# A change to a kernel

A Trainium2 kernel in raw Bass. Each change is traced through the code before it is run; then its result is given, and at the end why.

## The inputs

From the reference program:

~~~python
D_MODEL = 1024
BATCH = 1
SEQ = 1024
DEPTH = 1
N_MIXERS = 2
POOL_EXPAND = 2
D_POOL = POOL_EXPAND * D_MODEL
POOL_WINDOWS = (2, 4, 8, 16)
N_POOL_GROUPS = len(POOL_WINDOWS)
POOL_GROUP = D_POOL // N_POOL_GROUPS
HEAD_DIM = 64
N_HEADS = D_MODEL // HEAD_DIM
N_KV = 4
HPG = N_HEADS // N_KV
D_ATT = N_HEADS * HEAD_DIM
D_KV = N_KV * HEAD_DIM
N_BRANCH = 3
CMP_BLOCK = 32
CMP_STRIDE = 16
CMP_HIDDEN = 4 * HEAD_DIM
SEL_BLOCK = 64
SEL_TOPN = 8
WINDOW = 256
Q_BLOCK = 64
NSA_SPLITS = (D_ATT, D_KV, D_KV, D_KV, D_KV, D_KV, D_KV, D_ATT, N_BRANCH * N_HEADS)
NSA_VALUE_SLOTS = (2, 4, 6)
D_NSA_IN = sum(NSA_SPLITS)
N_POOL_LAYERS = (DEPTH + N_MIXERS - 1) // N_MIXERS
N_NSA_LAYERS = DEPTH // N_MIXERS
DN_ALPHA = (2.0 * DEPTH) ** 0.25
DN_BETA = (8.0 * DEPTH) ** -0.25
LN_EPS = 1e-5
NEG_INF = -1e30
FORCE_SCORE = 1e9
DEPTH_2 = 2
GRID_W = 64
CTX_LEN = 256
N_HEADS_2 = D_MODEL // HEAD_DIM
A_KV_HEADS = 4
A_GROUPS = N_HEADS_2 // A_KV_HEADS
A_WINDOW = 128
A_BLOCK = 128
def setup_inputs(seed=0):
    out = dict(first_inputs(seed))
    for name, value in second_inputs(seed + 1).items():
        if name != "x":
            out[name + "_2"] = value
    return out
def setup_inputs(seed=0):
    import zlib
    import numpy as np
    out = dict(_drawn_inputs(seed))
    spreads = {}
    factors = {'ln_b': 2.734,
     'pool_scale': 79.561,
     'b_ada_2': 8.0,
     'a_sink_2': 44.691,
     'b_rel_bias_2': 4.474,
     'ctx_2': 2.864}
    for name, (base, spread) in spreads.items():
        noise = np.random.default_rng([zlib.crc32(name.encode()), seed]).standard_normal(out[name].shape)
        drawn = base * np.exp(spread * noise) if base else spread * noise
        out[name] = __import__('jax').numpy.asarray(drawn.astype(out[name].dtype))
    for name, factor in factors.items():
        out[name] = (out[name] * factor).astype(out[name].dtype)
    return out
~~~

## The kernel

This version passes the check below. Parts that the changes do not touch are left out, as marked.

~~~python
from contextlib import ExitStack
import numpy as np
import concourse.bass as bass
from concourse import mybir
F32 = mybir.dt.float32
F32R = mybir.dt.float32r
ALU = mybir.AluOpType
ACT = mybir.ActivationFunctionType
P = 128
D = 1024
S = 1024
C = 256
TC = S + C
KT = D // P
HALF = 512
UNIT = KT * P
HD = 64
HEADS = 16
PAIRS = HEADS // 2
Q_SCALE = HD ** -0.5
LN_EPS = 1e-5
ALPHA_1 = 2.0 ** 0.25
ALPHA_2 = 4.0 ** 0.25
MASKED = -1e30
NO_MAX = 3e38
SLOTS = 4
GROUPS = 4
# ... lines 28 to 33 left out
ADA_UNITS = 48
# ... lines 35 to 39 left out
A_CHUNK = GROUPS * L1_CHUNKS
AO_CHUNK = A_CHUNK + 20 * 3
B_CHUNK = AO_CHUNK + 8 * 3
# ... lines 43 to 48 stand in the diff
ROWS = S // GRID
B_TILES = 8
B_STEPS = 2 * B_TILES
KEY_COL = (0, 8, 24, 32)
COL_TYPE = (0, 1, 1, 2)
KEY_ROWS, KEY_COLS = 12, 32
LAT_KEYS = KEY_ROWS * KEY_COLS
KEYS = LAT_KEYS + C
# ... lines 57 to 60 left out
LAST_BIAS_USE = ((1, 6), (1, 7), (0, 0), (0, 2), (0, 3), (0, 4))
# ... lines 62 to 64 left out
def free_counts(first_half, l0, n):
    last = {}
# ... lines 67 to 69 left out
class Chain:
    def __init__(self, eng, sem):
        self.eng, self.sem, self.base, self.local, self.at, self.per = eng, sem, 0, 0, 0, 0
    def begin(self, at, per):
        self.base += self.local if self.per == 0 else 0
        self.at, self.per, self.local = at, per, 0
    def end(self, times):
        assert self.local == self.per, (self.local, self.per)
        self.base += self.per * times
        self.at = self.per = self.local = 0
    def __call__(self, ins, alone=None):
        ins.then_inc(self.sem, 1)
        self.local += 1
        wait = self.eng.wait_ge(self.sem, self.at * self.per + (self.base + self.local))
        if alone is not None:
            wait.then_inc(alone, 1)
def build(nc, a):
    ctx = ExitStack()
    sems = {}
    def sem(name):
        sems[name] = ctx.enter_context(nc.semaphore(name))
        return sems[name]
# ... lines 92 to 94 left out
    def sb(name, shape, dt=F32, offset=None):
        size = 4 * int(np.prod(shape[1:]))
        size = (size + 31) // 32 * 32
        where = at[0] if offset is None else offset
        assert where + size <= limit, (name, where + size - limit)
        if offset is None:
            at[0] += size
        return nc.alloc_sbuf_tensor_at(name, shape, dt, offset=where)
# ... lines 103 to 105 left out
    ident = sb("ident", [P, P])
    vecs = sb("vecs", [P, 4 * KT + 16 + ADA_UNITS])
    ln_g1, ln_b1, ln_g2, ln_b2 = (vecs[:, KT * n:KT * (n + 1)] for n in range(4))
    pool_scale = vecs[:, 4 * KT:4 * KT + 16]
    b_ada = vecs[:, 4 * KT + 16:]
    ada = sb("ada", [P, ADA_UNITS, 2])
    par = sb("par", [P, 12, KT])
    sink_neg = sb("sink_neg", [P, HEADS])
    corr = sb("corr", [P, GROUPS, PAD])
    minus_half = sb("minus_half", [P, 1])
# ... lines 116 to 121 stand in the diff
    row_rec = sb("row_rec", [P, SLOTS])
    row_mask = sb("row_mask", [P, 2, KEY_ROWS])
# ... lines 124 to 126 left out
    act_buf = sb("act_buf", [P, KT, TC])
# ... lines 128 to 139 left out
    def gate_tile(n):
        if n < 2:
            return sz01[:, n, :].rearrange("p (a b) -> p a b", b=C)
        return act_buf[:, 4 * (n - 2):4 * (n - 2) + 4, S:TC]
    at[0] = region
# ... lines 145 to 153 stand in the diff
    res = sb("res", [P, 2, TC], offset=after_u)
    def attention_part(x, q_len, v_tiles, slots):
        q_parts = [sb(f"{x}q_parts{h}", [P, q_len], F32R) for h in range(2)]
        k_hi = [sb(f"{x}k_hi{h}", [P, TC], F32R) for h in range(2)]
# ... lines 158 to 172 left out
    bias = sb("bias", [P, 2, 2, KEYS])
# ... lines 174 to 180 left out
    def bank(n, count=1):
        return psum[:, n * HALF:(n + count) * HALF]
    pj = [bank(6), bank(7)]
    ps_score = [bank(0, 2), bank(2, 2)]
    ps_pt = bank(4, 2)
# ... lines 186 to 191 left out
    w_loaded = [sem("w_loaded0"), sem("w_loaded1")]
    w_hi_done, w_split = sem("w_hi_done"), sem("w_split")
    ada_loaded, ada_done = sem("ada_loaded"), sem("ada_done")
    pj_done, pj_free = sem("pj_done"), [sem("pj_free0"), sem("pj_free1")]
    const_loaded, ctx_loaded = sem("const_loaded"), sem("ctx_loaded")
# ... lines 197 to 206 stand in the diff
    v_turned, v_ready = sem("v_turned"), sem("v_ready")
    tab_loaded, bias_ready = sem("tab_loaded"), sem("bias_ready")
    score_done, logit_done, prob_done = sem("score_done"), sem("logit_done"), sem("prob_done")
    rec_done, prob_scaled = sem("rec_done"), sem("prob_scaled")
    pt_done, pt_dve, pt_act = sem("pt_done"), sem("pt_dve"), sem("pt_act")
    pv_done, gated = sem("pv_done"), sem("gated")
    o_hi_done, o_split = sem("o_hi_done"), sem("o_split")
    out_scaled, out_ready = sem("out_scaled"), sem("out_ready")
    out_stored = [sem("out_stored0"), sem("out_stored1")]
    dve_step, pool_step = sem("dve_step"), sem("pool_step")
    dve_waited, pool_waited = sem("dve_waited"), sem("pool_waited")
    block = ctx.enter_context(nc.Block())
    def start_at_one(eng, ready, value, signals):
        for s in signals:
            eng.wait_ge(ready, value).then_inc(s, 1)
    def after(eng, signal, count):
        return eng.wait_ge(signal, count + 1)
# ... lines 224 to 227 left out
    def col(t, n, lo=None, hi=None):
        lo, hi = lo or 0, hi or t.shape[2]
        return t[:, bass.ds(n, 1), lo:hi].rearrange("p a n -> p (a n)")
# ... lines 231 to 256 left out
    def _(sp):
# ... lines 258 to 312 left out
    def _(pool):
        step = Chain(pool, pool_step)
        def loads(turn):
            return 16 * turn + 16
        def split(n, slot, loaded, used=None):
# ... lines 318 to 322 left out
            pool.tensor_tensor(w_lo[:, slot, :], w_raw[:, slot, :], w_hi[:, slot, :].bitcast(F32),
                               ALU.subtract).then_inc(w_split, 1)
# ... lines 325 to 332 left out
        def rstds(first, tiles):
            if first == 0:
                pool.wait_ge(pool_step, 1)
            with pool.Fori(0, tiles // 2) as i:
                for s in range(2):
                    t = 2 * i + (first + s)
                    pool.wait_ge(ln_var, t + 1)
                    if first or s:
                        after(pool, ln_norm, t - 1)
                    pool.tensor_tensor(rstd[:, s:s + 1], var_eps[:, s:s + 1], minus_half[:, :],
                                       ALU.pow).then_inc(ln_rstd, 1)
# ... lines 344 to 350 stand in the diff
                if layer == 0:
                    x = act_buf[:, k, S:TC]
                    ins = pool.tensor_scalar(x, x, ALPHA_2, None, ALU.mult)
                ins.then_inc(res_ready, 1)
# ... lines 355 to 368 left out
        pool.memset(bias[:, :, :, LAT_KEYS:KEYS], 0.0).then_inc(pool_step, 1)
# ... lines 370 to 373 left out
        def bias_tile(j, b):
            half, kind, slot = b // 3, b % 3, b % 2
# ... lines 376 to 378 left out
            for h in range(2):
                back, tile = LAST_BIAS_USE[b]
# ... lines 381 to 387 left out
                pool.tensor_tensor(dst, dst, rm, ALU.add).then_inc(bias_ready, 1)
# ... lines 389 to 399 left out
        with pool.Fori(0, KT // 2 - 1) as i:
            for l in range(2):
                split(2 * i + (BO_UNIT + 2 + l), l, loads(i + (BO_UNIT + 2) // 2),
                      4 * i + (BO_CHUNK + 2 + 2 * l))
        last = S // P + TC // P
        pool.wait_ge(ctx_loaded, 16 * 6)
        with pool.Fori(0, S // P // 2) as i:
# ... lines 407 to 416 stand in the diff
        def product(out, w, x, first, last):
            (wh, wl), (xh, xl) = w, x
            pe.matmul(out, wh, xh, start=first, stop=False)
            pe.matmul(out, wh, xl, start=False, stop=False)
            return pe.matmul(out, wl, xh, start=False, stop=last)
        def project(n, slot, half, l0, x_hi, x_lo, chunks, kts=KT):
            pe.wait_ge(w_split, n + 1)
            l = l0
            for o in range(KT // kts):
                for t0, tn in chunks:
                    after(pe, pj_free[l % 2], half + l // 2)
                    out = pj[l % 2][:, 0:tn]
                    for k in range(kts):
                        w = (o * kts + k) * P
                        mm = product(out, (w_hi[:, slot, w:w + P], w_lo[:, slot, w:w + P]),
                                     (x_hi[:, k, t0:t0 + tn], x_lo[:, k, t0:t0 + tn]), k == 0, k == kts - 1)
                    mm.then_inc(pj_done, 1)
                    l += 1
        start_at_one(pe, x_split, 1, (ln_back, pv_done))
        pe.wait_ge(x_split, KT)
        with pe.Fori(0, GROUPS) as g:
            l = 0
            for u in range(L1_UNITS):
# ... lines 440 to 443 left out
                n, half = g * L1_UNITS + u, g * (L1_CHUNKS // 2)
                if u < 8:
                    project(n, u % 2, half, l, x_hi, x_lo, LAT_CHUNKS)
                    l += 2
# ... lines 448 to 483 stand in the diff
                    pe.wait_ge(v_ready, v_base + (n - 1))
                for i, t in enumerate(tiles):
                    tr = pe.transpose(bank(4 + n % 2)[:, i * P:(i + 1) * P], vt[:, t * P:(t + 1) * P], ident[:, :])
                tr.then_inc(v_turned, 1)
# ... lines 488 to 497 left out
        def attention(h0, p0, steps, scores, width, keys, logits, prob_t, v, free):
            def turn_probs(s):
# ... lines 500 to 503 left out
                for c in range(n):
                    at = c * P if c < dve_tiles(n) else PT_ACT + (c - dve_tiles(n)) * P
                    tr = pe.transpose(ps_pt[:, at:at + P], logits[s % SLOTS][:, c0 + c * P:c0 + (c + 1) * P], ident[:, :])
                tr.then_inc(pt_done, 1)
            def outputs(s):
# ... lines 509 to 515 left out
                r, tiles = slice(h * HD, (h + 1) * HD), keys(p)
# ... lines 517 to 530 left out
        def a_scores(s):
            t, h = s // 2, s % 2
# ... lines 533 to 544 stand in the diff
            with pe.Fori(0, 4) as i:
                half = 3 * i + (c // 2 + 3)
                h0, p0 = i * A_STEPS + 4 * m * A_STEPS, i * A_TILES + 4 * m * A_TILES
                after(pe, gated, p0)
# ... lines 549 to 560 left out
        def output_projection(n, c, chunks, layer):
            pe.wait_ge(o_split, KT * (layer + 1))
            count = 2 * len(chunks)
            with pe.Fori(0, KT // 2) as i:
# ... lines 565 to 571 stand in the diff
            def near(k):
                return k[:, 0:S].rearrange("p (r c) -> p r c", c=GRID)[
                    :, 4 * half:4 * half + KEY_ROWS, KEY_COL[cb]:KEY_COL[cb] + KEY_COLS]
            for c, n, k in ((0, LAT_KEYS, near), (LAT_KEYS, C, lambda k: k[:, S:TC])):
                yield head_scores(h, bq_parts, bk_hi, bk_lo, ps_score[h][:, P + c:P + c + n],
                                  lambda q: q[:, t * P:(t + 1) * P], k)
# ... lines 578 to 589 stand in the diff
            wait_read(free_counts(half, 5, 3))
            v0 = j * VSETS_B + 2 * VSETS_A
# ... lines 592 to 596 left out
            project(n + 3, 1, half, 9, u_hi, u_lo, LAT_CHUNKS[1:])
            for s in range(2, 4):
                score(s, h0, b_scores)
# ... lines 600 to 606 stand in the diff
                 (corr[:, :, :], a["corr"]), (row_mask[:, :, :], a["row_mask"]), (col_mask[:, :, :], a["col_mask"]),
                 (sink_neg[:, :], bass.AP(tensor=a["sink"].tensor, offset=0, ap=[[0, P], [1, HEADS]])),
                 (c_in[:, :, :], bass.AP(tensor=a["c_rows"].tensor, offset=0, ap=[[0, P], [D, 2], [1, D]]))]
        for dst, src in loads:
            act.dma_start(dst, src).then_inc(const_loaded, 16)
# ... lines 612 to 614 left out
        for k in range(KT):
            act.wait_ge(x_loaded[k], 16)
            act.activation(x_hi[:, k, :], act_buf[:, k, 0:S], ACT.Copy).then_inc(x_hi_done, 1)
        act.wait_ge(const_loaded, 16 * len(loads))
        for who in range(2):
            act.activation(c_silu[who], c_in[:, who, :], ACT.Silu).then_inc(c_ready, 1)
        for k in range(KT):
            act.wait_ge(x_split, k + 1)
            act.activation(act_buf[:, k, 0:S], act_buf[:, k, 0:S], ACT.Copy, scale=ALPHA_1).then_inc(x_scaled, 1)
        with act.Fori(0, GROUPS) as g:
            c, half = g * L1_CHUNKS, g * (L1_CHUNKS // 2)
            for i in range(4):
                after(act, u_used, g * 4 + i)
                for h in range(2):
                    wait_chunk(c + (2 * i + h))
                    act.activation(u_pad[:, PAD + h * HALF:PAD + (h + 1) * HALF], pj[h], ACT.Copy).then_inc(pj_free[h], 1)
            for i in range(4):
                for h in range(2):
                    wait_chunk(c + (8 + 2 * i + h))
                    act.activation(gate_tile(i)[:, 2 * h:2 * h + 2, :], pj[h].rearrange("p (a b) -> p a b", b=C),
                                   ACT.Silu).then_inc(pj_free[h], 1)
            for i in range(4):
# ... lines 637 to 685 stand in the diff
                wait_chunk(c + l)
                act.activation(dst[:, t0:t0 + tn], pj[l % 2][:, 0:tn], func, scale=scale).then_inc(pj_free[l % 2], 1)
        def probs(s, h0, width, end, logits):
            act.wait_ge(logit_done, h0 + (s + 1))
            c0, n, lg = width(s), s % SLOTS, logits[s % SLOTS]
            act.activation(lg[:, c0:end], lg[:, c0 + 1:end + 1], ACT.Exp, scale=-1.0,
                           bias=neg_max[:, n:n + 1], accum_out=row_sum[:, n:n + 1]).then_inc(prob_done, 1)
        def scale(s, h0, width, end, logits):
            act.wait_ge(rec_done, h0 + (s + 1))
            n, pr = s % SLOTS, logits[s % SLOTS][:, width(s):KEYS]
            act.activation(pr, pr, ACT.Copy, scale=row_rec[:, n:n + 1]).then_inc(prob_scaled, 1)
# ... lines 697 to 701 left out
        def softmax(steps, prob_t, *soft):
            h0, width = soft[:2]
            for p in range(steps // 2):
                for s in (2 * p, 2 * p + 1):
# ... lines 706 to 708 left out
                    act.activation(prob_t[:, s % 2, d:n, :], ps_pt[:, PT_ACT:PT_ACT + (n - d) * P].rearrange(
                        "p (t q) -> p t q", q=P), ACT.Copy).then_inc(pt_act, 1)
                    if s + 2 < steps:
                        probs(s + 2, *soft)
                for s in (2 * p + 2, 2 * p + 3):
                    if s < steps:
                        scale(s, *soft)
        def split_outputs(layer, tokens, tiles):
# ... lines 717 to 725 stand in the diff
                after(act, pv_done, 4 * A_STEPS)
            take_projection(c, None, 0, ALL_CHUNKS, a_tmp)
            act.wait_ge(k_split, 4 * (m + 1))
            take_projection(c, None, 3, ALL_CHUNKS, a_tmp)
            if m == 0:
                act.wait_ge(res_stored, 16 * KT)
            with act.Fori(0, 4) as i:
# ... lines 733 to 740 left out
                first_probs(*soft)
                take_projection(ci, None, 5, ALL_CHUNKS[2:], gates, func=ACT.Silu)
# ... lines 743 to 752 stand in the diff
            after(act, pv_done, h0)
            for h in range(2):
                wait_chunk(c + h)
                act.activation(b_tmp_q[:, h * HALF:(h + 1) * HALF].rearrange("p (b r c) -> p b r c", b=4, r=8),
                               pj[h].rearrange("p (r b c) -> p b r c", b=4, r=8), ACT.Copy,
                               scale=Q_SCALE).then_inc(pj_free[h], 1)
            take_projection(c, None, 2, ALL_CHUNKS, b_tmp_k)
            act.wait_ge(k_split, 4 * j + 4 * 3)
            for n, (t0, tn) in enumerate(ALL_CHUNKS):
                l = 5 + n
                wait_chunk(c + l)
                if n < 2:
                    src = pj[l % 2].rearrange("p (r c) -> p r c", c=GRID)
                    for cb in range(4):
                        dst = b_vt[:, cb * HALF + n * C:cb * HALF + (n + 1) * C].rearrange("p (r c) -> p r c", c=KEY_COLS)
                        ins = act.activation(dst, src[:, :, KEY_COL[cb]:KEY_COL[cb] + KEY_COLS], ACT.Copy)
# ... lines 769 to 774 stand in the diff
            first_probs(*soft)
            take_projection(c, None, 9, LAT_CHUNKS[1:], gates, func=ACT.Silu)
# ... lines 777 to 795 stand in the diff
                after(dve, pj_free[b], v)
            src, lo, sh = u_pad, 0, 1
# ... lines 798 to 804 left out
            dve.scalar_tensor_tensor(m[:, PAD:], src[:, PAD:], 1.0 / w, u_pad[:, PAD:], ALU.mult,
                                     ALU.subtract).then_inc(u_used, 1)
            after(dve, u_used, 4 * g + i + 1)
            step(dve.tensor_copy(m_hi[:, i, :], m[:, PAD:]))
            dve.tensor_tensor(m_lo[:, i, :], m[:, PAD:], m_hi[:, i, :].bitcast(F32), ALU.subtract).then_inc(m_split, 1)
            dve.wait_ge(m_split, 4 * g + i + 1)
        def modulation(n):
            dve.wait_ge(ada_loaded, 16 * (n + 1))
            dve.wait_ge(c_ready, 2)
            for who in range(2):
                ins = dve.tensor_tensor_reduce(ada_products, w_ada[:, :], c_silu[who], 1.0, b_ada[:, n:n + 1], ALU.mult, ALU.add,
                                               ada[:, n, who:who + 1])
                if who == 0:
# ... lines 818 to 823 stand in the diff
            for i in range(4):
                window(g, i)
# ... lines 826 to 828 left out
            for i in range(4):
                for h in range(2):
                    wait_chunk(c + 16 + 2 * i + h)
                    gt = gate_tile(i)[:, 2 * h:2 * h + 2, :]
                    dve.scalar_tensor_tensor(gt, pj[h].rearrange("p (a b) -> p a b", b=C), pool_scale[:, 4 * g + i:4 * g + i + 1],
                                             gt, ALU.mult, ALU.mult).then_inc(pj_free[h], 1)
                if i == 1:
                    modulation(ADA * g + 8)
                if i % 2:
                    for n in (i - 1, i):
                        dve.wait_ge(g_hi_done, 4 * g + n + 1)
                        dve.tensor_tensor(g_lo[:, n, :].rearrange("p (a b) -> p a b", b=C), gate_tile(n),
                                          g_hi[:, n, :].bitcast(F32).rearrange("p (a b) -> p a b", b=C),
                                          ALU.subtract).then_inc(g_split, 1)
# ... lines 843 to 845 left out
            for o in range(KT):
                for h in range(2):
                    wait_chunk(c + 24 + 2 * o + h)
                    y = act_buf[:, o, h * HALF:(h + 1) * HALF]
# ... lines 850 to 903 stand in the diff
                step(dve.tensor_copy(part[r, :], src[r, :]))
            for r, o, part in zip(heads, heads[::-1], parts):
                dve.tensor_tensor(part[o, :], src[r, :], part[r, :].bitcast(F32), ALU.subtract).then_inc(q_split, 1)
        def split_keys(hi, lo, src):
            for r, part in zip(heads, hi):
                step(dve.tensor_copy(part[r, :], src[r, :]))
            for r, o, part in zip(heads, heads[::-1], hi):
                dve.tensor_copy(part[o, :], src[r, :]).then_inc(k_split, 1)
                dve.tensor_tensor(lo[r, :], src[r, :], part[r, :].bitcast(F32), ALU.subtract).then_inc(k_split, 1)
# ... lines 913 to 918 left out
        def take_values(places, v_base):
            for n, v in enumerate(places):
                dve.wait_ge(v_turned, v_base + (n + 1))
                rows, width = v.shape[1:]
                dve.tensor_copy(v, bank(4 + n % 2)[:, 0:rows * width].rearrange("p (t n) -> p t n", n=width)).then_inc(v_ready, 1)
# ... lines 924 to 962 left out
        def split_outputs(layer, tokens):
            with dve.Fori(0, KT) as k:
                dve.wait_ge(o_hi_done, k + (layer * KT + 1))
                dve.tensor_tensor(col(u_lo, k, 0, tokens), col(act_buf, k, 0, tokens),
                                  col(u_hi, k, 0, tokens).bitcast(F32), ALU.subtract).then_inc(o_split, 1)
        def residual_sums(layer, c, chunks):
# ... lines 969 to 973 left out
            with dve.Fori(0, KT // 2) as i:
                for s in range(2):
                    o = 2 * i + s
                    dve.wait_ge(res_loaded[s], i * 16 + (layer * 16 * (KT // 2) + 16))
                    for n, (t0, tn) in enumerate(chunks):
                        l = s * count + n
                        wait_chunk(2 * count * i + (c + l))
# ... lines 981 to 988 stand in the diff
            for b, v in free_counts(c // 2, 0, 3).items():
                after(dve, pj_free[b], v)
# ... lines 991 to 993 left out
            with dve.Fori(0, 4) as i:
                step.begin(i, 7)
                half = 3 * i + (c // 2 + 3)
                h0, p0 = i * A_STEPS + 4 * m * A_STEPS, i * A_TILES + 4 * m * A_TILES
                for b, v in free_counts(half, 0, 3).items():
                    after(dve, pj_free[b], v).then_inc(dve_waited, 1)
# ... lines 1000 to 1002 left out
                for n in range(SLOTS):
                    ins = dve.tensor_copy(alog[n][:, KEYS + 1:KEYS + 2], sink_neg[:, bass.ds(2 * i + (8 * m + n % 2), 1)])
# ... lines 1005 to 1008 left out
                        lambda s: a_mask[:, a_tile(s // 2)[3]:a_tile(s // 2)[3] + KEYS - a_tile(s // 2)[0]],
                        lambda s: alog[s % SLOTS][:, KEYS + 1:KEYS + 2], aprob_t, alog, lambda s: None, gate)
# ... lines 1011 to 1018 stand in the diff
            h0, p0 = j * B_STEPS + STEPS_A, j * B_TILES + OT_A
            for b, v in free_counts(half, 0, 2).items():
                after(dve, pj_free[b], v)
# ... lines 1022 to 1033 left out
            def gate(p, out):
                half_rows, cb = p // 4, p % 4
                y = act_buf[:, bass.ds(j, 1), half_rows * HALF:(half_rows + 1) * HALF].rearrange("p a (r c) -> p (a r) c", c=GRID)
                return out.rearrange("p (r c) -> p r c", c=16), y[:, :, cb * 16:(cb + 1) * 16]
            softmax(h0, p0, B_STEPS, lambda s: 0, bias_of, lambda s: NO_MAX, bprob_t, blog, built, gate)
# ... lines 1039 to 1046 stand in the diff
def four_tiles(w, ot):
    return w[:, ot * P:(ot + 2) * P].reshape(4, P, 2, P).transpose(1, 2, 0, 3).reshape(P, UNIT)
# ... lines 1049 to 1075 left out
def shape_tables():
# ... lines 1077 to 1082 left out
    for half in range(2):
        first = np.clip(8 * half + rr - 4, 0, ROWS - 8)[:, None]
# ... lines 1085 to 1087 left out
    for kind, cb in enumerate((0, 1, 3)):
        first = np.clip(cb * 16 + qq - 8, 0, GRID - 16)[:, None]
# ... lines 1090 to 1092 left out
    col = np.arange(P)
    before, behind = (np.where(seen, 0, MASKED) for seen in (col[None] >= p[:, None], col[None] <= p[:, None]))
# ... lines 1095 to 1130 left out
~~~

## The check

Each version is built for the chip and then run in the instruction-level simulator with its race detector on. The run must end, and the outputs must be finite and agree with the reference within bounds. A version can fail by a data race, a semaphore race, a deadlock, NaN or inf, wrong values, a read of memory that it has not written, or a refusal by the build. The simulator fills memory that was never written with NaN and refuses most reads of bytes that still belong to an earlier tile. The race detector takes semaphore waits and drains, with what follows from them, as order. Queue order serves between TensorE's matmuls and transposes, except in the row-tile case below; on another engine it does not order a compute instruction's write after an earlier compute instruction's read, whatever the distance. It also counts as data races, when nothing orders them, two engines on one PSUM bank and 32-partition quadrant, reads included; two matmuls from different row tiles of one tiling mode into one bank and quadrant; and two Pool instructions in which different Q7 cores both read or both write the same 16 partitions, the cores being counted from each operand's start partition. A wait on an engine's compute instruction covers its earlier compute instructions. Most reads of SBUF or PSUM bytes last written under another tensor's name are refused, padding included.

## Change 1, to the kernel above

~~~diff
--- before.py
+++ after.py
@@ -43,6 +43,14 @@
 BO_CHUNK = B_CHUNK + 10 * PAIRS
 LAT_CHUNKS = [(0, HALF), (HALF, HALF)]
 ALL_CHUNKS = LAT_CHUNKS + [(S, C)]
+MODS = [(ch, k) for ch in range(len(ALL_CHUNKS)) for k in range(KT)]
+MOD_SLOTS = 4
+def mods_after(t, tiles):
+    per = {4: (0, 2), 5: (2, 4), 6: (4, 6), 7: (6, 8), 8: (8, 12), 9: (12, 16)}
+    rest = [n for v, (_, hi) in per.items() if v < tiles for n in [hi]][-1]
+    if t == tiles:
+        return range(rest, len(MODS))
+    return range(*per.get(t, (0, 0)))
 A_TILES = S // P + C // P
 A_STEPS = 2 * A_TILES
 GRID = 64
@@ -116,6 +124,7 @@
     stats = sb("stats", [P, 2, 12])
     mean_var = sb("mean_var", [P, 2, 2])
     var_eps = sb("var_eps", [P, 2])
+    neg_mean = sb("neg_mean", [P, 2])
     rstd = sb("rstd", [P, 2])
     neg_max = sb("neg_max", [P, SLOTS])
     row_sum = sb("row_sum", [P, SLOTS])
@@ -145,9 +154,8 @@
     u_hi = sb("u_hi", [P, KT, TC], F32R)
     u_lo = sb("u_lo", [P, KT, TC], F32R)
     after_u = at[0]
-    z_tile = sb("z_tile", [P, 2, D], offset=after_u + 12288)
     x_hat = sb("x_hat", [P, 2, D], offset=after_u + 12288 + 8192)
-    u_tmp = sb("u_tmp", [P, 2, TC], offset=after_u)
+    u_tmp = sb("u_tmp", [P, MOD_SLOTS, HALF], offset=after_u)
     out_tile = sb("out_tile", [P, 2, D], offset=after_u + 12288 + 16384)
     g_row = sb("g_row", [P, D], offset=after_u + 12288 + 24576)
     b_row = sb("b_row", [P, D], offset=after_u + 12288 + 28672)
@@ -197,10 +205,10 @@
     x_loaded = [sem(f"x_loaded{k}") for k in range(KT)]
     x_hi_done, x_split, x_scaled, c_ready = sem("x_hi_done"), sem("x_split"), sem("x_scaled"), sem("c_ready")
     u_used, m_split, g_hi_done, g_split = sem("u_used"), sem("m_split"), sem("g_hi_done"), sem("g_split")
-    ln_tile, ln_turned, ln_var, ln_rstd = sem("ln_tile"), sem("ln_turned"), sem("ln_var"), sem("ln_rstd")
+    ln_turned, ln_var, ln_rstd, ln_centred = sem("ln_turned"), sem("ln_var"), sem("ln_rstd"), sem("ln_centred")
     ln_norm, ln_back, ln_stored = sem("ln_norm"), sem("ln_back"), sem("ln_stored")
     par_ready = sem("par_ready")
-    mod_done, mod_split, mod_hi = sem("mod_done"), sem("mod_split"), sem("mod_hi")
+    mod_done, mod_split = sem("mod_done"), sem("mod_split")
     res_ready, res_stored = sem("res_ready"), sem("res_stored")
     res_loaded = [sem("res_loaded0"), sem("res_loaded1")]
     q_split, k_split = sem("q_split"), sem("k_split")
@@ -344,7 +352,7 @@
         def residuals(layer):
             pool.wait_ge(par_ready, layer + 1)
             for k in range(KT):
-                pool.wait_ge(mod_done, layer * KT + k + 1)
+                pool.wait_ge(mod_done, len(MODS) * layer + 2 * KT + k + 1)
                 x = act_buf[:, k, 0:S]
                 ins = pool.tensor_scalar(x, x, par[:, 4 + 6 * layer, k:k + 1], par[:, 5 + 6 * layer, k:k + 1],
                                          ALU.mult, ALU.add)
@@ -407,10 +415,9 @@
             for s in range(2):
                 t = 2 * i + (last + s)
                 pool.wait_ge(ln_var, t + 1)
-                after(pool, ln_norm, t - 1)
                 pool.tensor_tensor(rstd[:, s:s + 1], var_eps[:, s:s + 1], minus_half[:, :],
                                    ALU.pow).then_inc(ln_rstd, 1)
-                pool.wait_ge(out_scaled, 2 * i + (s + 1))
+                after(pool, out_scaled, 2 * i + (s + 1))
                 pool.tensor_tensor(out_tile[:, s, :], out_tile[:, s, :], b_row[:, :], ALU.add).then_inc(out_ready, 1)
     @block.tensor
     def _(pe):
@@ -448,36 +455,32 @@
                 else:
                     project(n, u % 2, half, l, *((m_hi, m_lo) if u < 10 else (g_hi, g_lo)), LAT_CHUNKS, kts=4)
                     l += 4
-        def normalise(first, tiles, back=True):
-            def to_rows(t, s):
-                pe.wait_ge(ln_tile, t + 1)
-                if not isinstance(t, int) or t >= 2:
-                    after(pe, ln_norm, t - 1)
+        def normalise(first, tiles, chunks, last=False):
+            def to_rows(t):
+                if t >= 2 and last:
+                    pe.wait_ge(ln_centred, t - 1)
+                elif first + t >= 2:
+                    after(pe, ln_norm, first + t - 1)
                 for k in range(KT):
-                    tr = pe.transpose(bank(2 * s, 2)[:, k * P:(k + 1) * P], z_tile[:, s, k * P:(k + 1) * P], ident[:, :])
+                    tr = pe.transpose(bank(2 * (t % 2), 2)[:, k * P:(k + 1) * P], act_buf[:, k, t * P:(t + 1) * P],
+                                      ident[:, :])
                 tr.then_inc(ln_turned, 1)
-            def to_columns(t, s):
-                after(pe, ln_norm, t + 1)
-                if not isinstance(t, int) or t >= 1:
-                    after(pe, ln_stored, t)
+            def to_columns(t):
+                after(pe, ln_norm, first + t + 1)
+                if first + t:
+                    after(pe, ln_stored, first + t)
                 for k in range(KT):
-                    tr = pe.transpose(ps_pt[:, k * P:(k + 1) * P], x_hat[:, s, k * P:(k + 1) * P], ident[:, :])
+                    tr = pe.transpose(ps_pt[:, k * P:(k + 1) * P], x_hat[:, t % 2, k * P:(k + 1) * P], ident[:, :])
                 tr.then_inc(ln_back, 1)
-            if not back:
-                with pe.Fori(0, tiles // 2) as i:
-                    for s in range(2):
-                        to_rows(2 * i + (first + s), s)
-                return
-            to_rows(first, 0)
-            with pe.Fori(0, tiles // 2 - 1) as i:
-                to_rows(2 * i + (first + 1), 1)
-                to_columns(2 * i + first, 0)
-                to_rows(2 * i + (first + 2), 0)
-                to_columns(2 * i + (first + 1), 1)
-            to_rows(first + tiles - 1, 1)
-            to_columns(first + tiles - 2, 0)
-            to_columns(first + tiles - 1, 1)
-        normalise(0, S // P)
+            for b in range(2):
+                after(pe, pj_free[b], chunks // 2)
+            for t in range(tiles):
+                to_rows(t)
+                if t and not last:
+                    to_columns(t - 1)
+            if not last:
+                to_columns(tiles - 1)
+        normalise(0, S // P, A_CHUNK)
         def values(vt, sets, base, v_base):
             for n, tiles in enumerate(sets):
                 if n >= 2:
@@ -533,12 +536,13 @@
             for c, k0, n in a_tile(t)[1]:
                 yield head_scores(h, aq_parts, ak_hi, ak_lo, ps_score[h][:, P + c:P + c + n],
                                   lambda q: q[:, t * P:(t + 1) * P], lambda k: k[:, k0:k0 + n])
-        after(pe, mod_split, KT)
         for m in range(2):
             n, c = A_UNIT + 10 * m, A_CHUNK + 30 * m
             if m:
                 after(pe, gated, 4 * A_TILES)
-            project(n, 0, c // 2, 0, u_hi, u_lo, ALL_CHUNKS)
+            for l in range(3):
+                after(pe, mod_split, KT * (l + 1))
+                project(n, 0, c // 2, l, u_hi, u_lo, ALL_CHUNKS[l:l + 1])
             project(n + 1, 1, c // 2, 3, u_hi, u_lo, ALL_CHUNKS)
             wait_read(free_counts(c // 2, 3, 3))
             values(a_tmp, [range(0, 4), range(4, 8), range(8, 10)], VSETS_A * m, VSETS_A * m)
@@ -565,7 +569,7 @@
                 for s in range(2):
                     project(2 * i + (n + s), s, (count // 2) * i + c // 2, s * len(chunks), u_hi, u_lo, chunks)
         output_projection(AO_UNIT, AO_CHUNK, ALL_CHUNKS, 0)
-        normalise(S // P, TC // P)
+        normalise(S // P, TC // P, B_CHUNK)
         def b_scores(s):
             t, h = s // 2, s % 2
             half, cb = t // 4, t % 4
@@ -578,12 +582,14 @@
         def b_keys(p):
             half, cb = p // 4, p % 4
             return [cb * 4 + half + n for n in range(3)] + [16, 17]
-        after(pe, mod_split, 2 * KT)
         with pe.Fori(0, PAIRS) as j:
             n, half = 4 * j + B_UNIT, 5 * j + B_CHUNK // 2
             h0, p0 = j * B_STEPS + STEPS_A, j * B_TILES + OT_A
             after(pe, gated, p0)
-            project(n, 0, half, 0, u_hi, u_lo, LAT_CHUNKS)
+            for l in range(2):
+                after(pe, mod_split, len(MODS) + KT * (l + 1))
+                project(n, 0, half, l, u_hi, u_lo, LAT_CHUNKS[l:l + 1])
+            after(pe, mod_split, 2 * len(MODS))
             project(n + 1, 1, half, 2, u_hi, u_lo, ALL_CHUNKS)
             project(n + 2, 0, half, 5, u_hi, u_lo, ALL_CHUNKS)
             project(n + 3, 1, half, 8, u_hi, u_lo, LAT_CHUNKS[:1])
@@ -600,7 +606,7 @@
             pe.wait_ge(v_ready, v0 + VSETS_B)
             attention(h0, p0, B_STEPS, b_scores, lambda s: 0, b_keys, blog, bprob_t, b_value, free_counts(half, 0, 10))
         output_projection(BO_UNIT, BO_CHUNK, LAT_CHUNKS, 1)
-        normalise(S // P + TC // P, S // P, back=False)
+        normalise(S // P + TC // P, S // P, BO_CHUNK + 2 * KT, last=True)
     @block.scalar
     def _(act):
         loads = [(ident[:, :], a["ident"]), (vecs[:, :], a["vecs"]),
@@ -637,49 +643,39 @@
                 for b, v in free_counts(half, 16 + 2 * i, 2).items():
                     after(act, pj_free[b], v)
                 act.activation(g_hi[:, i, :].rearrange("p (a b) -> p a b", b=C), gate_tile(i), ACT.Copy).then_inc(g_hi_done, 1)
-        def normalise(first, tiles, back=True):
-            def set_out(t, s, col0):
-                if not isinstance(t, int) or t >= 2:
-                    act.wait_ge(ln_turned, t - 1)
-                act.activation(z_tile[:, s, :].rearrange("p (k n) -> p k n", n=P), act_buf[:, :, bass.ds(col0, P)],
-                               ACT.Copy).then_inc(ln_tile, 1)
-            def take(t, col0):
-                after(act, ln_back, t + 1)
-                act.activation(act_buf[:, :, bass.ds(col0, P)], ps_pt[:, :].rearrange("p (k n) -> p k n", n=P),
+        def modulate(layer, n):
+            ch, k = MODS[n]
+            t0, tn = ALL_CHUNKS[ch]
+            q = 6 * layer + (2 if ch == 2 else 0)
+            n += len(MODS) * layer
+            if n >= MOD_SLOTS:
+                after(act, mod_split, n - MOD_SLOTS + 1)
+            f, o = par[:, q, k:k + 1], par[:, q + 1, k:k + 1]
+            x = act_buf[:, k, t0:t0 + tn]
+            act.activation(u_tmp[:, n % MOD_SLOTS, 0:tn], x, ACT.Identity, scale=f, bias=o)
+            act.activation(u_hi[:, k, t0:t0 + tn], x, ACT.Identity, scale=f, bias=o).then_inc(mod_done, 1)
+        def normalise(first, tiles, layer):
+            for t in range(tiles):
+                for n in mods_after(t, tiles):
+                    modulate(layer, n)
+                act.wait_ge(ln_back, first + t + 2)
+                act.activation(act_buf[:, :, t * P:(t + 1) * P], ps_pt[:, :].rearrange("p (k n) -> p k n", n=P),
                                ACT.Copy).then_inc(ln_stored, 1)
-            if not back:
-                with act.Fori(0, tiles // 2) as i:
-                    for s in range(2):
-                        set_out(2 * i + (first + s), s, i * (2 * P) + s * P)
-                return
-            for s in range(2):
-                set_out(first + s, s, s * P)
-            with act.Fori(0, tiles // 2 - 1) as i:
-                for s in range(2):
-                    set_out(2 * i + (first + 2 + s), s, i * (2 * P) + (2 + s) * P)
-                    take(2 * i + (first + s), i * (2 * P) + s * P)
-            for s in range(2):
-                take(first + tiles - 2 + s, (tiles - 2 + s) * P)
-        def wait_sums(c):
-            for b in range(2):
-                after(act, pj_free[b], c // 2)
-        def modulate(layer):
-            act.wait_ge(par_ready, layer + 1)
+                if t == 3:
+                    act.wait_ge(par_ready, layer + 1)
+                if t % 4 == 3 or t == tiles - 1:
+                    after(act, ln_stored, first + t + 1)
             if layer == 0:
                 act.wait_ge(ctx_loaded, 16 * 4)
-            after(act, ln_stored, (S // P, S // P + TC // P)[layer])
-            q = 6 * layer
-            with act.Fori(0, KT // 2) as i:
-                for s in range(2):
-                    k = 2 * i + s
-                    if layer or s:
-                        after(act, mod_split, 2 * i + (layer * KT + s - 1))
-                    elif s == 0:
-                        after(act, mod_split, 2 * i)
-                    for lo, hi, f in ((0, S, 0), (S, TC, 2)):
-                        ins = act.activation(u_tmp[:, s, lo:hi], col(act_buf, k, lo, hi), ACT.Identity,
-                                             scale=par[:, q + f, bass.ds(k, 1)], bias=par[:, q + f + 1, bass.ds(k, 1)])
-                    ins.then_inc(mod_done, 1)
+            for n in mods_after(tiles, tiles):
+                modulate(layer, n)
+        def centre(tiles):
+            for t in range(tiles):
+                act.wait_ge(ln_var, S // P + TC // P + t + 1)
+                if t >= 2:
+                    after(act, out_scaled, t - 1)
+                act.activation(x_hat[:, t % 2, :], bank(2 * (t % 2), 2), ACT.Identity,
+                               bias=neg_mean[:, t % 2:t % 2 + 1]).then_inc(ln_centred, 1)
         def take_projection(c, half, l0, chunks, dst, func=ACT.Copy, scale=1.0):
             for n, (t0, tn) in enumerate(chunks):
                 l = l0 + n
@@ -717,9 +713,7 @@
             after(act, gated, tiles)
             with act.Fori(0, KT) as k:
                 act.activation(col(u_hi, k, 0, tokens), col(act_buf, k, 0, tokens), ACT.Copy).then_inc(o_hi_done, 1)
-        wait_sums(A_CHUNK)
-        normalise(0, S // P)
-        modulate(0)
+        normalise(0, S // P, 0)
         for m in range(2):
             c = A_CHUNK + 30 * m
             if m:
@@ -743,10 +737,7 @@
                 softmax(A_STEPS, aprob_t, *soft)
         split_outputs(0, TC, OT_A)
         residual_loads(act, 0, AO_CHUNK, ALL_CHUNKS)
-        wait_sums(B_CHUNK)
-        normalise(S // P, TC // P)
-        modulate(1)
-        act.wait_ge(res_stored, 16 * 2 * KT)
+        normalise(S // P, TC // P, 1)
         with act.Fori(0, PAIRS) as j:
             c = 10 * j + B_CHUNK
             h0, p0 = j * B_STEPS + STEPS_A, j * B_TILES + OT_A
@@ -769,6 +760,7 @@
                 else:
                     ins = act.activation(b_vt[:, 4 * HALF:4 * HALF + C], pj[l % 2][:, 0:tn], ACT.Copy)
                 ins.then_inc(pj_free[l % 2], 1)
+            act.wait_ge(res_stored, 16 * 2 * KT)
             gates = col(act_buf, j, 0, S)
             take_projection(c, None, 8, LAT_CHUNKS[:1], gates, func=ACT.Silu)
             soft = h0, lambda s: 0, KEYS, blog
@@ -777,19 +769,18 @@
             softmax(B_STEPS, bprob_t, *soft)
         split_outputs(1, S, OT_A + PAIRS * B_TILES)
         residual_loads(act, 1, BO_CHUNK, LAT_CHUNKS)
-        wait_sums(BO_CHUNK + 2 * KT)
-        normalise(S // P + TC // P, S // P, back=False)
+        centre(S // P)
     @block.vector
     def _(dve):
         step = Chain(dve, dve_step)
         def wait_chunk(c):
             dve.wait_ge(pj_done, c + 1)
-        start_at_one(dve, x_loaded[0], 16, (ada_done, u_used, ln_norm, mod_split, pt_dve, gated))
-        dve.wait_ge(const_loaded, 16 * 7)
-        step(dve.tensor_scalar(sink_neg[:, :], sink_neg[:, :], -1.0, None, ALU.mult))
+        start_at_one(dve, x_loaded[0], 16, (ada_done, u_used, ln_norm, mod_split, pt_dve, gated, out_scaled))
         for k in range(KT):
             dve.wait_ge(x_hi_done, k + 1)
             dve.tensor_tensor(x_lo[:, k, :], act_buf[:, k, 0:S], x_hi[:, k, :].bitcast(F32), ALU.subtract).then_inc(x_split, 1)
+        dve.wait_ge(const_loaded, 16 * 7)
+        step(dve.tensor_scalar(sink_neg[:, :], sink_neg[:, :], -1.0, None, ALU.mult))
         def window(g, i):
             w, half = WINDOWS[g], g * (L1_CHUNKS // 2)
             for b, v in free_counts(half, 2 * i, 2).items():
@@ -818,6 +809,23 @@
                     step(ins)
             ins.then_inc(ada_done, 1)
             after(dve, ada_done, n + 1)
+        def factors():
+            after(dve, ada_done, ADA_UNITS)
+            for layer, g, b in ((0, ln_g1, ln_b1), (1, ln_g2, ln_b2)):
+                n, q = 24 * layer, 6 * layer
+                for who in range(2):
+                    shift, scale = ada[:, n:n + KT, who], ada[:, n + KT:n + 2 * KT, who]
+                    f, o = par[:, q + 2 * who, :], par[:, q + 2 * who + 1, :]
+                    if layer == 0 and who == 1:
+                        step(dve.tensor_scalar(f, scale, 1.0, None, ALU.add))
+                        step(dve.tensor_copy(o, shift))
+                        continue
+                    step(dve.tensor_scalar(f, scale, 1.0, None, ALU.add))
+                    step(dve.tensor_tensor(o, f, b, ALU.mult))
+                    step(dve.tensor_tensor(o, o, shift, ALU.add))
+                    step(dve.tensor_tensor(f, f, g, ALU.mult))
+                step(dve.tensor_scalar(par[:, q + 4, :], g, ALPHA_2, None, ALU.mult))
+                dve.tensor_scalar(par[:, q + 5, :], b, ALPHA_2, None, ALU.mult).then_inc(par_ready, 1)
         for g in range(GROUPS):
             c = g * L1_CHUNKS
             step(dve.memset(u_pad[:, 0:PAD], 0.0))
@@ -850,54 +858,52 @@
                     dve.tensor_tensor(y, pj[h], y, ALU.add).then_inc(pj_free[h], 1)
                 if o in (1, 3):
                     modulation(ADA * g + 10 + o // 2)
-        after(dve, ada_done, ADA_UNITS)
-        for layer, g, b in ((0, ln_g1, ln_b1), (1, ln_g2, ln_b2)):
-            n, q = 24 * layer, 6 * layer
-            for who in range(2):
-                shift, scale = ada[:, n:n + KT, who], ada[:, n + KT:n + 2 * KT, who]
-                f, o = par[:, q + 2 * who, :], par[:, q + 2 * who + 1, :]
-                if layer == 0 and who == 1:
-                    step(dve.tensor_scalar(f, scale, 1.0, None, ALU.add))
-                    step(dve.tensor_copy(o, shift))
-                    continue
-                step(dve.tensor_scalar(f, scale, 1.0, None, ALU.add))
-                step(dve.tensor_tensor(o, f, b, ALU.mult))
-                step(dve.tensor_tensor(o, o, shift, ALU.add))
-                step(dve.tensor_tensor(f, f, g, ALU.mult))
-            step(dve.tensor_scalar(par[:, q + 4, :], g, ALPHA_2, None, ALU.mult))
-            dve.tensor_scalar(par[:, q + 5, :], b, ALPHA_2, None, ALU.mult).then_inc(par_ready, 1)
-        def normalise(first, tiles, last=False):
-            with dve.Fori(0, tiles // 2) as i:
-                step.begin(i, 6)
-                for s in range(2):
-                    t = 2 * i + (first + s)
-                    rows = bank(2 * s, 2)
-                    dve.wait_ge(ln_turned, t + 1)
-                    step(dve.bn_stats(stats[:, s, 0:6], rows[:, 0:HALF]))
-                    step(dve.bn_stats(stats[:, s, 6:12], rows[:, HALF:D]), dve_waited)
-                    step(dve.bn_aggr(mean_var[:, s, :], stats[:, s, :]))
-                    dve.tensor_scalar(var_eps[:, s:s + 1], mean_var[:, s, 1:2], LN_EPS, None, ALU.add).then_inc(ln_var, 1)
-                    dve.wait_ge(ln_rstd, t + 1)
-                    if first or s:
-                        if not last:
-                            after(dve, ln_back, t - 1)
-                    elif not last:
-                        after(dve, ln_back, 2 * i)
-                    dve.tensor_scalar(x_hat[:, s, :], rows, mean_var[:, s, 0:1], rstd[:, s:s + 1], ALU.subtract,
-                                      ALU.mult).then_inc(ln_norm, 1)
-                    if last:
-                        after(dve, ln_norm, t + 1)
-                        dve.wait_ge(out_stored[s], i * 16 + 16)
-                        dve.tensor_tensor(out_tile[:, s, :], x_hat[:, s, :], g_row[:, :], ALU.mult).then_inc(out_scaled, 1)
-            step.end(tiles // 2)
-        def split_modulated(layer):
-            with dve.Fori(0, KT // 2) as i:
-                for s in range(2):
-                    k = 2 * i + s
-                    dve.wait_ge(mod_done, 2 * i + (layer * KT + s + 1))
-                    dve.tensor_copy(col(u_hi, k), u_tmp[:, s, :]).then_inc(mod_hi, 1)
-                    dve.wait_ge(mod_hi, 2 * i + (layer * KT + s + 1))
-                    dve.tensor_tensor(col(u_lo, k), u_tmp[:, s, :], col(u_hi, k).bitcast(F32), ALU.subtract).then_inc(mod_split, 1)
+                if o == 4 and g == GROUPS - 1:
+                    factors()
+        def statistics(t, first, last=False):
+            n, rows = t % 2, bank(2 * (t % 2), 2)
+            dve.wait_ge(ln_turned, first + t + 1)
+            step(dve.bn_stats(stats[:, n, 0:6], rows[:, 0:HALF]))
+            step(dve.bn_stats(stats[:, n, 6:12], rows[:, HALF:D]))
+            step(dve.bn_aggr(mean_var[:, n, :], stats[:, n, :]))
+            if last:
+                dve.tensor_scalar(neg_mean[:, n:n + 1], mean_var[:, n, 0:1], -1.0, None, ALU.mult)
+            dve.tensor_scalar(var_eps[:, n:n + 1], mean_var[:, n, 1:2], LN_EPS, None, ALU.add).then_inc(ln_var, 1)
+        def low_part(layer, n):
+            ch, k = MODS[n]
+            t0, tn = ALL_CHUNKS[ch]
+            n += len(MODS) * layer
+            dve.wait_ge(mod_done, n + 1)
+            dve.tensor_tensor(u_lo[:, k, t0:t0 + tn], u_tmp[:, n % MOD_SLOTS, 0:tn], u_hi[:, k, t0:t0 + tn].bitcast(F32),
+                              ALU.subtract).then_inc(mod_split, 1)
+        def normalise(first, tiles, layer):
+            statistics(0, first)
+            for t in range(tiles):
+                if t + 1 < tiles:
+                    statistics(t + 1, first)
+                n = t % 2
+                dve.wait_ge(ln_rstd, first + t + 1)
+                if first + t >= 2:
+                    after(dve, ln_back, first + t - 1)
+                dve.tensor_scalar(x_hat[:, n, :], bank(2 * n, 2), mean_var[:, n, 0:1], rstd[:, n:n + 1], ALU.subtract,
+                                  ALU.mult).then_inc(ln_norm, 1)
+                for n in mods_after(t, tiles):
+                    low_part(layer, n)
+            for n in mods_after(tiles, tiles):
+                low_part(layer, n)
+            after(dve, mod_split, len(MODS) * (layer + 1))
+        def normalise_last(first, tiles):
+            dve.wait_ge(ctx_loaded, 16 * 6)
+            statistics(0, first, last=True)
+            for t in range(tiles):
+                if t + 1 < tiles:
+                    statistics(t + 1, first, last=True)
+                n = t % 2
+                dve.wait_ge(ln_rstd, first + t + 1)
+                dve.wait_ge(ln_centred, t + 1)
+                dve.wait_ge(out_stored[n], 16 * (t // 2 + 1))
+                dve.scalar_tensor_tensor(out_tile[:, n, :], x_hat[:, n, :], rstd[:, n:n + 1], g_row[:, :], ALU.mult,
+                                         ALU.mult).then_inc(out_scaled, 1)
         heads = (slice(0, HD), slice(HD, P))
         def split_queries(parts, src):
             for r, part in zip(heads, parts):
@@ -981,8 +987,7 @@
                         g = ada[:, bass.ds(o + (24 * layer + 16), 1), n // 2].rearrange("p a -> p a")
                         dve.scalar_tensor_tensor(col(act_buf, o, t0, t0 + tn), pj[l % 2][:, 0:tn], g, res[:, s, t0:t0 + tn],
                                                  ALU.mult, ALU.add).then_inc(pj_free[l % 2], 1)
-        normalise(0, S // P)
-        split_modulated(0)
+        normalise(0, S // P, 0)
         dve.wait_ge(ctx_loaded, 16 * 4)
         for m in range(2):
             c = A_CHUNK + 30 * m
@@ -1011,8 +1016,7 @@
             step.end(4)
         split_outputs(0, TC)
         residual_sums(0, AO_CHUNK, ALL_CHUNKS)
-        normalise(S // P, TC // P)
-        split_modulated(1)
+        normalise(S // P, TC // P, 1)
         with dve.Fori(0, PAIRS) as j:
             step.begin(j, 4)
             half = 5 * j + B_CHUNK // 2
@@ -1039,8 +1043,7 @@
         step.end(PAIRS)
         split_outputs(1, S)
         residual_sums(1, BO_CHUNK, LAT_CHUNKS)
-        dve.wait_ge(ctx_loaded, 16 * 6)
-        normalise(S // P + TC // P, S // P, last=True)
+        normalise_last(S // P + TC // P, S // P)
     ctx.close()
 def columns_of(w, cols):
     return w[:, cols].reshape(KT, P, P).transpose(1, 0, 2).reshape(P, UNIT)
~~~

### Trace

1. Inventory, in the diff's order.
- `MODS` holds 24 pairs (3 chunks × 8 k). `mods_after` sets when each runs.
- `neg_mean` adds 32 bytes. `z_tile` goes, and `u_tmp` becomes [P,4,512].
- `ln_tile` and `mod_hi` go; `ln_centred` comes.
- Pool: a new `mod_done` count, the last loop loses its `ln_norm` wait, and `out_scaled` now starts at one.
- PE: transposes read `act_buf` directly, loops are unrolled, and projections wait per chunk on `mod_split`.
- ACT: `modulate` writes `u_tmp` and `u_hi`; `centre` reads banks 0-3; the `res_stored` wait moves.
- DVE: `factors` moves earlier, with new `statistics`, `low_part`, `normalise` and `normalise_last`.

2. Schedule. With tiles=8, t=4,5,6,7 give 0-1, 2-3, 4-5, 6-7; `rest`=8, so the tail is 8..23. With tiles=10, t=8 gives 8-11, t=9 gives 12-15, and the tail is 16..23. Each index runs once. Chunk 0 needs tiles 0-3, and ACT waits `after(act, ln_stored, first + t + 1)` at t=3. Chunk 1 is covered at t=7, chunk 2 of layer 1 at t=9, and chunk 2 of layer 0 by `ctx_loaded`. ACT therefore reads its own stores only behind a wait.

3. Do PE transposes start on finished sums and free banks? `after(pe, pj_free[b], chunks // 2)` for both banks asks for every chunk released. The last `act_buf` writes are DVE sums carrying those increments. For the end, B_CHUNK + 80 + 16 equals `BO_CHUNK + 2 * KT`. Banks 0-3 were last read by DVE's modulations, before its last sums, in the first call, and by softmax work that precedes the output projection in the later ones. Closed.

4. PE/DVE/ACT/Pool cycle in layer 0.
- PE issues rows 0, rows 1, columns 0, rows 2.
- DVE does statistics 0, statistics 1, norm 0. Pool needs only `ln_var` 1 for rstd 0.
- Rows 2 waits `ln_norm` >= 2, which norm 0 gives from its start of 1.
- Middle trip t=5: statistics 6 needs rows 6 (`ln_norm` >= 6, norm 4) behind columns 4, which needs tiles 0-3 stored.
- ACT stores tile 4 after mods 0-1, which have no slot wait. For t=6, mod 5 waits `mod_split` >= 3, so low parts 0 and 1, done at t=4.
- Last t=7: there is no further statistics call, and columns 7 needs norm 7 and tile 6 stored.
- Layer 1, t=8: mod 11 (global 35) waits `mod_split` >= 33, so 32 low parts, local 0-7, finished at t=7.

No cycle appears.

5. Can DVE overwrite `mean_var` while its own older norm reads it? Queue order would not serve. Statistics t+1 waits `ln_turned`; those rows waited for norm t-1 through `after(pe, ln_norm, first + t - 1)`. The chain is DVE, PE, DVE, and it also frees the PSUM banks. `stats` is rewritten only after the `bn_aggr` step wait. `var_eps` is rewritten after DVE waited `ln_rstd` of t-1. `x_hat` slot reuse waits `ln_back` >= first+t, meaning columns t-2. Each of these is ordered.

6. `ps_pt`: columns t wait `after(pe, ln_stored, first + t)`, so ACT has read the previous contents. Later `values` writes banks 4 and 5, after PE has waited for all of `mod_split`, which follows ACT's stores.

7. `u_tmp` slots. Global n waits for n-3 low parts, indices 0..n-4, exactly the previous user of slot n%4. The low part itself waited on `mod_done`, so ACT's write after its own write is covered too. The increment sits on the `u_hi` activation, which covers the `u_tmp` activation before it. Chunk 2 writes and reads 256 columns, so nothing unwritten is read. `u_hi` keeps its F32R type, and DVE subtracts the same two values as before.

8. Is `u_tmp` reused early? ACT's first projection store now depends only on eight low parts of chunk 0, while low parts 20-23 may still read `u_tmp`. `u_tmp` covers `after_u` to +8192. `res` shares those bytes, but its last DVE reads precede `pj_free`, PE and `ln_back`. The allocation lines of the attention buffers are left out. The visible `attention_part` allocates `q_parts` first: 10240 bytes for A and 8192 for B if it starts at `after_u`. DVE writes those after `after(dve, mod_split, len(MODS) * (layer + 1))`. The place of `a_tmp` and `b_tmp_q` is unprinted, so this stays a risk without a finding.

9. Residuals. Pool waits `24*layer + 16 + k + 1`, which is mod (2,k). Chunks 0 and 1 are then finished for every k, and the chunk 2 read of column k is done. In-place scaling of 0:S and S:TC is therefore safe. ACT's first printed write into `act_buf` in B is `gates`, and `act.wait_ge(res_stored, 16 * 2 * KT)` stands before it. DVE's gate writes come later still.

10. PE projections. For l=0,1,2 the wait is `mod_split` >= 9, 17, 25, matching chunk-major order; layer 1 uses 33, 41 and then 49. `pj_free` arguments with l0=l give the same bank and count as the former single call. DVE's low parts need no PE work beyond the columns already issued, so the early projection cannot block them.

11. `factors` at o==4. The printed modulations end at o=1 and o=3 with units 10 and 11 of the last group, so `ada_done` 49 has been reached if the unprinted ones precede it. `vecs` is covered by the moved `const_loaded` wait, still before any window or modulation. Chain steps outside Fori add to `base + local`, and the next `begin` folds them in, so removing `begin(i, 6)` leaves counts right.

12. Final norm.
- Rows 0 waits `ln_norm` >= 18 and rows 1 >= 19; the total is 1+8+10=19. Both pass.
- Rows t>=2 waits `ln_centred` >= t-1, so tile t-2 has been read by ACT.
- `centre` waits `ln_var` of the tile, after `bn_stats` and after `neg_mean`, which is earlier on DVE. ACT and DVE do not meet in one bank.
- `x_hat` reuse waits `out_scaled` >= t, so tiles to t-2 are scaled.
- `neg_mean` and `mean_var` for t+2 follow `ln_centred`, PE and `ln_turned`.

13. Pool in the last loop. `out_scaled` starts at 1, so tile t waits for t+2, its own product. `rstd[s]` is overwritten two tiles later, after that wait. DVE waits `ln_rstd`, `ln_centred` t+1 and `out_stored` 16, 16, 32, and so on, the old counts. Trip t=7 issues no statistics and ends. The result (x−mean)·rstd·g + b is the same arithmetic.

14. Operand legality. ACT reads two PSUM banks and writes SBUF, with a `[P,1]` bias. `scalar_tensor_tensor` reads SBUF only, all from partition 0. PE transposes read fp32 SBUF slices of 128 columns. Growth is 32 bytes; the total cannot be formed from the printed lines.

15. Weighing. No printed line breaks an order, count or value. The riskiest new access is ACT's `u_tmp` write at slot n%4 against DVE's low part; `after(act, mod_split, n - MOD_SLOTS + 1)` closes it. The remainder is the unseen placement of temporaries and any unprinted wait that still counts `mod_split` or `mod_done` by the old totals; such a fault would be a data race. The forecast is a pass.

Verdict before the run: it passes the check (chance of passing: 79 in 100).

### Result

The version passed the check.

## Why change 1 passed

A near version failed with a data race:

~~~text
RaceCondition: Single-core race (core 0)
WRITE(b_q_parts0_106) without proper synchronization with prior op READ(u_tmp_85) which is DVE instruction #1448, but this WRITE is only synchronized with DVE instructions through #1447.
Prior Instruction I-8073 : DVE TensorTensor wait:S[mod_done]>=45 out=[dt.float32r@u_lo_83_set+6144:[[10240, 128], [1, 256]]] in=[dt.float32@u_tmp_85_set:[[2048, 128], [1, 256]], dt.float32@u_hi_82_set+6144:[[10240, 128], [1, 256]]] op=AluOpType.subtract  update:S[mod_split]++1
[cut]
~~~

From that version to this one:

~~~diff
--- before.py
+++ after.py
@@ -892,4 +892,5 @@
             for n in mods_after(tiles, tiles):
                 low_part(layer, n)
+            after(dve, mod_split, len(MODS) * (layer + 1))
         def normalise_last(first, tiles):
             dve.wait_ge(ctx_loaded, 16 * 6)
~~~

The tightest place is the reuse of `u_tmp` bytes by the attention buffers. `low_part` reads `u_tmp` on DVE, and DVE itself then writes the query parts. The check's rule is that queue order does not order a write after an earlier read on that engine, so a wait is needed. It is `after(dve, mod_split, len(MODS) * (layer + 1))`, which for layer 1 asks for 49, meaning all 48 low parts.

The near version lacks only that line. Its message pairs a write of `b_q_parts0` with the read by the subtract that waits `mod_done` 45: global n=44, slot 0. Synchronisation through #1447 likely means n=43: ACT's mod 47 waits `mod_split` >= 45, so 44 low parts, and DVE inherits this through `mod_done`.

Nothing else closes the gap in B. PE's first two projections wait only 33 and 41; the 49 comes before `project(n + 1, ...)`, while DVE waits just `free_counts(half, 0, 2)`. In A, `free_counts(c // 2, 0, 3)` also covers chunk 2, whose projection waits 25, so layer 0 was likely ordered even without the line (the message names only B).

On a chip. No chip run of this version is shown, and a pass in the simulator leaves that open.

The trace in hindsight. Step 8 decided it: it found `u_tmp` under `q_parts` and quoted the `mod_split` wait that orders DVE's writes. Step 15 instead ranked the slot reuse as riskiest.

False in step 8: ACT's first projection store "now depends only on eight low parts of chunk 0". ACT has already issued mod 23 of that layer, whose `after(act, mod_split, n - MOD_SLOTS + 1)` demands 20 low parts in layer 0 and 44 in layer 1. Its remark that low parts 20-23 may still be reading stands.

Steps 8 and 11 leaned on left-out lines: the place of `a_tmp` and `b_tmp_q`, and the earlier modulations. The pass settles both for the simulator's check.

To carry over. When a change lets consumers start after part of a split stage, check each buffer that later shares the stage's scratch bytes, including writes by the same Vector engine that did the reads, and find the wait that covers the last read.
